# A change to a kernel

A Trainium2 kernel in raw Bass. Each change is traced through the code before it is run; then its result is given, and at the end why.

## The inputs

From the reference program:

~~~python
D_MODEL = 1024
BATCH = 1
SEQ = 512
DEPTH = 1
ATT_PATTERNS = ((128, 1), (512, 4), (2048, 16))
ATT_GROUPS = len(ATT_PATTERNS)
ATT_HEADS = 8
ATT_HEAD_DIM = 64
ATT_WIDTH = ATT_HEADS * ATT_HEAD_DIM
ATT_BLOCK = 128
RWKV_WIDTH = D_MODEL
RWKV_HEAD_DIM = 64
RWKV_HEADS = RWKV_WIDTH // RWKV_HEAD_DIM
DECAY_LORA = 64
AAA_LORA = 64
GATE_LORA = 160
D_FF = 2816
CONV_WIDTH = 3
N_BRANCHES = 2
ATT_IN = ATT_GROUPS * 3 * ATT_WIDTH
RWKV_IN = 3 * RWKV_WIDTH + DECAY_LORA + AAA_LORA + GATE_LORA
GATE_IN = N_BRANCHES * D_MODEL
N_IN = ATT_IN + RWKV_IN + GATE_IN
RMS_EPS = 1e-6
GN_EPS = 64e-5
CHUNK = 64
Q_BLOCK = 128
MLA_HEADS = 8
MLA_NOPE = 64
MLA_ROPE = 32
MLA_QK = MLA_NOPE + MLA_ROPE
MLA_V = 64
Q_LORA = 256
KV_LORA = 128
ROPE_BASE = 10000.0
CA_HEADS = 8
CA_HEAD_DIM = 64
LEFT_CHUNKS = 8
BAND = (LEFT_CHUNKS + 1) * CHUNK
MAX_REL = 256
MLA_WIDTH = MLA_HEADS * MLA_V
CA_WIDTH = CA_HEADS * CA_HEAD_DIM
N_GROUPS = 4
EXPERTS_PER_GROUP = 8
TOP_K = 2
EXPERT_FF = 256
def setup_inputs(seed=0):
    out = dict(first_inputs(seed))
    for name, value in second_inputs(seed + 1).items():
        if name != "x":
            out[name + "_2"] = value
    return out
def setup_inputs(seed=0):
    import zlib
    import numpy as np
    out = dict(_drawn_inputs(seed))
    spreads = {}
    factors = {'norm1_w': 2.967,
     'b_gate': 4.536,
     'w2': 7.34,
     'a0': 4.233,
     'k_k': 4.53,
     'k_a': 3.9,
     'lnx_w': 4.505,
     'lnx_b': 7.19,
     'conv_b': 3.769,
     'g_mix_2': 4.79,
     'g_q_2': 8.0,
     'g_kv_2': 8.0,
     'b_rg_2': 18.691,
     'b_re_2': 17.972,
     'g_final_2': 7.793,
     'g_ffn_2': 5.404}
    for name, (base, spread) in spreads.items():
        noise = np.random.default_rng([zlib.crc32(name.encode()), seed]).standard_normal(out[name].shape)
        drawn = base * np.exp(spread * noise) if base else spread * noise
        out[name] = __import__('jax').numpy.asarray(drawn.astype(out[name].dtype))
    for name, factor in factors.items():
        out[name] = (out[name] * factor).astype(out[name].dtype)
    return out
~~~

## The kernel

This version passes the check below. Parts that the changes do not touch are left out, as marked.

~~~python
from contextlib import ExitStack
import numpy as np
import concourse.bass as bass
from concourse import mybir
F32 = mybir.dt.float32
F32R = mybir.dt.float32r
I32 = mybir.dt.int32
ACT = mybir.ActivationFunctionType
ALU = mybir.AluOpType
AX = mybir.AxisListType
P = 128
T = 512
D = 1024
KT = D // P
# ... lines 15 to 22 left out
NEG = -1e30
# ... lines 24 to 34 left out
def shape_constants():
    p = np.arange(P)[:, None]
    parts = []
    at = {}
    def add(name, a):
        at[name] = (sum(x.shape[1] for x in parts), a.shape[1])
        parts.append(np.ascontiguousarray(a, dtype=np.float32))
# ... lines 42 to 94 left out
    if engine in PRODUCTS[i][1]:
# ... lines 96 to 101 left out
        self.eng, self.sem, self.n, self.off = eng, sem, 0, 0
# ... lines 103 to 106 left out
    def done(self, ins):
        self.eng.wait_ge(self.sem, self(ins))
def build(nc, a, stop=99):
    with ExitStack() as ctx:
        offset_of = {}
        def sb(name, shape, dt=F32):
            offset_of[name] = -(-nc.sbuf_base // 32) * 32
            return ctx.enter_context(nc.sbuf_tensor(name, shape, dt))
        def sem(name):
            return ctx.enter_context(nc.semaphore(name))
# ... lines 117 to 120 left out
        small = sb("small", [P, 160])
        hT = sb("hT", [P, KT, T])[:, :, :]
        arena = sb("arena", [P, 37888])
        ps = ctx.enter_context(nc.psum_tensor("ps", [P, 8, 512], F32))
        def area(at, *dims):
            n = int(np.prod(dims))
            v = arena[:, at:at + n]
            if len(dims) == 1:
                return v
            if len(dims) == 2:
                return v.rearrange("p (a b) -> p a b", b=dims[1])
            return v.rearrange("p (a b c) -> p a b c", b=dims[1], c=dims[2])
# ... lines 133 to 137 left out
        ident, ones, headones, eye64 = cst("ident"), cst("ones"), cst("headones"), cst("eye64")
        ACC = area(36608, 5, 256)
# ... lines 140 to 153 left out
        QK = area(0, 24, T)
        VT = area(12288, 4, 1536)
        masks = area(18432, 1792)
        near, every4, every16 = masks[:, 0:256], masks[:, 256:768], masks[:, 768:1280]
# ... lines 158 to 162 left out
        H_HIGH = rounded("h_high", offset_of["arena"] + 19456 * 4, KT, T)
        H1_HIGH = rounded("h1_high", offset_of["arena"] + 24320 * 4, KT, T)
        W1_HIGH = rounded("w1_high", offset_of["arena"] + 20224 * 4, 2, SLOT)
        H_LOW = rounded("h_low", offset_of["hT"], KT, T)
# ... lines 167 to 173 left out
        QA, KA = area(6656, 8, T), area(10752, 8, T)
        VA = area(14848, 4, T)
        QB, KB, VB = area(16896, 4, T), area(18944, 4, T), area(20992, 4, T)
# ... lines 177 to 184 stand in the diff
        ANG = area(31232, 4, T)
        BROW = area(33280, 640)
        merged2, gate2 = area(6656, KT, T), area(4096, 2, T)
# ... lines 188 to 195 left out
        C2S = small[:, 88:96]
        mod2 = small[:, 96:144]
# ... lines 198 to 200 left out
        SEL, F1, F2 = [area(15136 + 128 * i_, 4, 32) for i_ in range(3)]
        RK, RM = area(15520, 4, 32), area(15648, 4, 34)
        NRD, SINK = area(15844, 4), area(15848, 12)
        IDX = area(15796, 8).bitcast(mybir.dt.uint32)
        WGT, ROW0, RANK2, RANK_IN, WGT_IN = [area(15804 + 8 * i_, 8) for i_ in range(5)]
# ... lines 206 to 213 stand in the diff
        RSTD = sb("rstd", [P, T])[:, :]
        full = [sem(f"full{i}") for i in range(R)]
        half_done = sem("half_done")
        freed = {"A": sem("freed_by_act"), "D": sem("freed_by_dve")}
        act_link, dve_link, pool_link = sem("act_link"), sem("dve_link"), sem("pool_link")
# ... lines 219 to 229 left out
        stepped, state_ready = sem("stepped"), sem("state_ready")
        y_made, mean_made, var_made, g_made = sem("y_made"), sem("mean_made"), sem("var_made"), sem("g_made")
# ... lines 232 to 240 stand in the diff
        silu_c, got_bias, got_pos, got_router = sem("silu_c"), sem("got_bias"), sem("got_positions"), sem("got_router")
        bias_row, bias_out = sem("bias_row"), sem("bias_out")
# ... lines 243 to 265 left out
        def full_value(m):
            up0, up1 = FIRST["up"], FIRST["up"] + 22
            ups = sum(1 for x in range(up0, min(m, up1 - 1) + 1) if x % R == m % R)
# ... lines 269 to 273 left out
        def bc(v, n):
            return v.unsqueeze(2).broadcast_to([v.shape[0], v.shape[1], n])
        def rep(v, n):
# ... lines 277 to 316 stand in the diff
            for src, dst in ((a["consts"][:, 0:CONST_AT["near"][0]], const[:]), (a["cols"], cols[:])):
                sp.dma_start(dst, src).then_inc(got_const, 16)
            xv = a["x"].rearrange("(k p) t -> p k t", p=P)
            n = [0]
            def load(src, parts=P):
                m = n[0]
                n[0] += 1
                if m >= R:
                    sp.wait_ge(half_done, 2 * (m - R) + 2)
                size = src.shape[1] * src.shape[2]
                dst = ring[0:parts, m % R, 0:size].rearrange("p (k c) -> p k c", c=src.shape[2])
                sp.dma_start(dst, src).then_inc(full[m % R], 16)
            def wcols(w, c0, nc_=256):
                return w.rearrange("(k p) c -> p k c", p=P)[:, :, c0:c0 + nc_]
            for j in range(8):
                load(wcols(a["w_ada"], j * 256))
                if j == 1:
                    sp.dma_start(x_in, xv).then_inc(got_x, 16)
            sp.dma_start(W2A2[0:64, :], a["w2"]).then_inc(got_lora, 16)
            sp.dma_start(W2A2[64:128, :], a["a2"]).then_inc(got_lora, 16)
            def load_ada(step):
                for i in ADA_STEPS[step]:
                    if i >= 2:
                        sp.wait_ge(ada_used, i - 1)
                    name, j = ("w_ada", 8 + i // 2) if i < 32 else ("w_ada_2", (i - 32) // 2)
                    rows = a[name].rearrange("(k p) c -> p k c", p=P)[:, i % 2 * 4:i % 2 * 4 + 4]
                    sp.dma_start(ADA_TILE[i % 2], rows[:, :, j * 256:j * 256 + 256]).then_inc(ada_full[i % 2], 16)
# ... lines 344 to 355 left out
            sp.wait_ge(made, 8 * len(PRODUCTS))
            sp.wait_ge(emptD, 4 * PER_QUAD["D"])
            sp.wait_ge(emptA, 4 * PER_QUAD["A"])
            sp.dma_start(G2[:, 0, :], a["g2"][0:128, :]).then_inc(got_g2, 16)
            sp.dma_start(G2[0:32, 1, :], a["g2"][128:160, :]).then_inc(got_g2, 16)
# ... lines 361 to 368 left out
            for i, c0 in enumerate(AFTER):
                load_ada(20 + i)
                load(wcols(a["w_in"], c0))
                if i == 3:
                    sp.wait_ge(half_done, 2 * FIRST["qk"])
                    sp.dma_start(masks, a["consts"][:, CONST_AT["near"][0]:CONST_AT["near"][0] + 1792]).then_inc(got_masks, 16)
            for g in range(4):
                load(wcols(a["w_att_out"], g * 256))
            if stop < 4:
                return
# ... lines 379 to 385 stand in the diff
            def up_load(m, j):
                for g in range(2):
                    dst = ring[:, m % R, :].rearrange("p (g k c) -> p g k c", g=2, c=P)[:, g]
                    sp.dma_start(dst, upv[:, g, :, j]).then_inc(full[m % R], 8 * 2)
            with sp.Fori(0, 5) as i:
                for j in range(R):
                    m = first + j
                    sp.wait_ge(half_done, i * (2 * R) + (2 * (m - R) + 2))
                    up_load(m, bass.ds(i * (R * P) + j * P, P))
            for j in range(20, 22):
                m = first + j
                sp.wait_ge(half_done, 2 * (m - R) + 2)
# ... lines 398 to 427 left out
            sp.wait_ge(half_done, 2 * n[0])
            sp.wait_ge(rounds_ready, 1)
            rounds = sp.value_load(NRD[0:1, 0:1].bitcast(I32), min_val=1, max_val=T // SLOTS)
            with sp.Fori(0, rounds) as r:
                with sp.Fori(0, 8) as i:
                    for j in range(2):
                        pair = r * 16 + i * 2 + j
                        for part, w, c_ in ((0, gv, 256), (1, uv, 256), (2, wd, D)):
                            sp.wait_ge(*((gu_done, pair * 2 + 1), (gu_done, pair * 2 + 2), (down_made, pair + 1))[part])
# ... lines 437 to 444 left out
        def _(pe):
# ... lines 446 to 451 left out
            def half(m, hf, bank, rhs, width=P, kts=KT, out=None, start=True, stop=True, inc=1, cols_=256, slot_=None):
                w = ring[:, m % R, 0:kts * cols_].rearrange("p (k c) -> p k c", c=cols_)
                dst = ps[0:width, bank, :] if out is None else out
                for k in range(kts):
                    mm = pe.matmul(dst, w[:, k, hf * P:hf * P + width], rhs(k),
                                   start=(start and k == 0), stop=(stop and k == kts - 1))
                mm.then_inc(half_done, inc)
# ... lines 459 to 727 left out
            def token_major(phase, count):
                drain_psum(pe, phase)
                for t in range(count):
                    wl, wh = split_slot()
                    for hf in range(2):
                        hh = 2 * t + hf
                        alternate(phase, hh)
                        for tt in range(2):
                            tok = (2 * hf + tt) * P
                            for k in range(KT):
                                for i_, (w_, x_) in enumerate(((wh, H_LOW), (wl, H1_HIGH), (wh, H1_HIGH))):
                                    mm = pe.matmul(ps[:, hh % 4, tt * 256:tt * 256 + 256], x_[:, k, tok:tok + P],
                                                   w_[:, k, :], start=(k == 0 and i_ == 0), stop=(k == KT - 1 and i_ == 2))
# ... lines 741 to 744 left out
            for g in range(4):
# ... lines 746 to 749 left out
                        pe.wait_ge(freed["A"], BEFORE["at_gate"]["A"] + i - 3)
                    split_half(wl, wh, hf, i % 4)
# ... lines 752 to 819 stand in the diff
            for t in range(4):
                m = slot()
                for hf in range(2):
# ... lines 823 to 825 left out
                    half(m, hf, hh % 4, lambda k: merged[:, k, :])
# ... lines 827 to 852 left out
            for mm_ in range(4):
                for part, kts in enumerate((8, 8, 6)):
# ... lines 855 to 859 left out
                    for hf in range(2):
# ... lines 861 to 863 left out
                        for k in range(kts):
                            kt = part * 8 + k
# ... lines 866 to 900 left out
            pe.matmul(ps[:, 7, :], ones, LSQ[:, 2, :], start=True, stop=True).then_inc(lat_sum, 1)
# ... lines 902 to 904 left out
            for h in range(8):
                m = slot()
                for hf in range(2):
                    alternate("lat2", o)
                    half(m, hf, o % 4, lambda k: QL[:, k, :], width=96, kts=2)
# ... lines 910 to 915 left out
                    pe.matmul(ps[0:64, o % 4, :], w[:, hf * 64:hf * 64 + 64], KV, start=True, stop=True).then_inc(half_done, 1)
                    o += 1
# ... lines 918 to 927 stand in the diff
            for t in range(4):
                m = slot()
                for hf in range(2):
# ... lines 931 to 933 left out
                    half(m, hf, hh % 4, lambda k: merged2[:, k, :])
# ... lines 935 to 972 left out
            with pe.Fori(0, rounds) as r:
                with pe.Fori(0, 8) as i:
                    for j in range(2):
                        pair = r * 16 + i * 2 + j
                        loaded = r * 256 + i * 32 + (j * 16 + 16)
                        pe.wait_ge(xe_ready, pair * 2 + 2)
# ... lines 979 to 1015 left out
        def _(act):
# ... lines 1017 to 1031 left out
            for i, (dst, rows) in enumerate(((LOW, P), (GLO, P), (GLO2, 32))):
                act.wait_ge(half_done, 2 * FIRST["lora"] + (1, 2, 4)[i])
                act.activation(dst[0:rows], ps[0:rows, i, :], ACT.Identity,
                               scale=OMU[0:rows, 24 + i:25 + i], bias=ZERO[0:rows]).then_inc(scaled, 1)
# ... lines 1036 to 1048 left out
            for q in range(4):
# ... lines 1050 to 1058 left out
                def scale_own(i):
# ... lines 1060 to 1062 left out
                    act.activation(tmp[hf][part], ps[:, (q * 6 + i) % 4, :], ACT.Identity,
                                   scale=OMU[:, o:o + 1], bias=ZERO).then_inc(scaled, 1)
# ... lines 1065 to 1110 left out
            def gate_copy(i):
                act.wait_ge(half_done, 2 * FIRST["rw_out"] + i + 1)
                act.activation(merged[:, i, :], ps[:, GATE_BANKS[i % 2], :], ACT.Identity,
                               bias=col("b_gate", 8 + i)).then_inc(freed["A"], 1)
# ... lines 1115 to 1124 left out
            def gates(phase):
                for g in range(4):
                    for hf in range(2):
# ... lines 1128 to 1133 left out
                        act.activation(gate2[:, i % 2, :], ps[:, i % 2, :], ACT.Sigmoid, bias=ZERO).then_inc(freed["A"], 1)
# ... lines 1135 to 1139 left out
            for k in range(KT):
                act.activation(H1_HIGH[:, k, :], hT[:, k, :], ACT.Copy).then_inc(h1_high, 1)
            def cast_weights(i):
# ... lines 1143 to 1148 left out
                act.activation(W1_HIGH[:, m % 2, :], ring[:, m % R, :], ACT.Copy).then_inc(w1_high, 1)
# ... lines 1150 to 1154 left out
            for i in range(12):
                act.wait_ge(half_done, 2 * FIRST["qk"] + 2 * i + 1)
                act.activation(QK[:, 2 * i, :], ps[:, 2 * i % 4, :], ACT.Copy).then_inc(freed["A"], 1)
                cast_weights(i + 2)
            for i in range(6):
                act.wait_ge(half_done, 2 * FIRST["v"] + 2 * i + 1)
                act.activation(VT[:, 0:2, i * 256:i * 256 + 256], ps[:, 2 * i % 4, :].rearrange("p (a b) -> p a b", b=256),
                               ACT.Copy).then_inc(freed["A"], 1)
                cast_weights(i + 14)
            for i in range(8):
                act.wait_ge(half_done, 2 * FIRST["at_gate"] + i + 1)
                if i == 0:
                    act.wait_ge(ada_used, ADA_TILES)
                act.activation(att_gate[:, i, :], ps[:, i % 4, :], ACT.Sigmoid, bias=col("b_gate", i)).then_inc(freed["A"], 1)
# ... lines 1169 to 1184 stand in the diff
                        g = turn_n[0]
# ... lines 1186 to 1207 stand in the diff
            act.wait_ge(half_done, 2 * FIRST["up"])
            norm_squares(1, xT)
            norm_root(1)
            up_first = FIRST["up"]
            def weights_high(j, i=0):
                m = up_first + j
                act.wait_ge(full[m % R], full_value(m) + 32 * i)
                act.activation(W_HIGH[:, j % 2, :], ring[:, m % R, :], ACT.Copy).then_inc(w_high, 1)
            def down_weights_high(d):
# ... lines 1217 to 1220 left out
                act.activation(W_HIGH[:, d % 2, 0:size], ring[:, m % R, 0:size], ACT.Copy).then_inc(w_high, 1)
            weights_high(0)
            weights_high(1)
            for k in range(KT):
                act.wait_ge(h_piece, k + 1)
                act.activation(H_HIGH[:, k, :], hT[:, k, :], ACT.Copy).then_inc(h_high, 1)
# ... lines 1227 to 1229 left out
            def up_scale(jj, hb, cb):
                for g in range(2):
# ... lines 1232 to 1234 left out
                    act.activation(cvt[jj % 2][g], ps[:, (2 * jj + g) % 4, :], ACT.Identity,
                                   scale=up_col(2, g, jj, cb), bias=up_col(3, g, jj, cb)).then_inc(convd, 1)
# ... lines 1237 to 1269 left out
            act.activation(ANG[:, 0:2, :], ANG[:, 0:2, :], ACT.Sin, bias=ZERO).then_inc(rotated, 1)
            def psum_out(phase, o, dst, src, v):
                act.wait_ge(half_done, 2 * FIRST[phase] + v)
                act.activation(dst, src, ACT.Copy).then_inc(freed["A"], 1)
# ... lines 1274 to 1286 left out
            lg.done(act.activation(LRT[:, 0, :], ps[:, 6, :], ACT.Ln, scale=1.0 / 256, bias=EPSC))
            lg.done(act.activation(LRT[:, 1, :], ps[:, 7, :], ACT.Ln, scale=1.0 / 128, bias=EPSC))
            act.activation(LRT, LRT, ACT.Exp, scale=-0.5, bias=ZERO).then_inc(lat_root, 2)
            for o in range(0, 16, 2):
                psum_out("lat2", o, QA[0:96, o // 2, :], ps[0:96, o % 4, :], o + 1)
            for o in range(16, 24, 2):
                psum_out("lat2", o, KA[0:64, o - 16, :], ps[0:64, o % 4, :], o + 1)
# ... lines 1294 to 1301 stand in the diff
            act.wait_ge(half_done, 2 * FIRST["moe"])
            norm_squares(4, xT)
# ... lines 1304 to 1307 left out
            act.activation(rt_e, rt_e, ACT.Exp).then_inc(route_exp, 1)
            for g in range(8):
                act.wait_ge(h2_made, g + 1)
                act.activation(H2T[:, g // 2, g % 2 * 512:g % 2 * 512 + 512], ps[:, 4 + g % 2, :], ACT.Copy).then_inc(h2_ready, 1)
            act.activation(SINK[:, 0:1], ZERO, ACT.Copy).then_inc(copied["A"], 1)
            for b in range(2):
                act.activation(SINK[:, 2 + b:3 + b], ZERO, ACT.Copy).then_inc(y_stored[b], 16)
# ... lines 1315 to 1317 left out
            def tokens(value, par, hf):
                act.wait_ge(gathered, value)
                act.activation(XE[:, par, 4 * hf:4 * hf + 4].rearrange("p k s -> p (k s)"), ps[:, hf, :], ACT.Copy).then_inc(xe_ready, 1)
            tokens(1, 0, 0)
            tokens(2, 0, 1)
            with act.Fori(0, rounds) as r:
                with act.Fori(0, 8) as i:
                    for j in range(2):
                        pair = r * 16 + i * 2 + j
                        act.wait_ge(gu_done, pair * 2 + 3)
# ... lines 1328 to 1330 left out
                        act.wait_ge(down_made, pair + 2)
                        act.wait_ge(y_stored[j], r * 128 + i * 16 + 16)
                        act.activation(YO[:, j, 0:512], ps[:, 4, :], ACT.Copy).then_inc(copied["A"], 1)
                        act.wait_ge(copied["A"], pair + 2)
                        act.wait_ge(copied["D"], pair + 2)
# ... lines 1336 to 1342 left out
        def _(pool):
# ... lines 1344 to 1346 left out
            for q in range(4):
                for li, b in enumerate(LEVELS):
                    for s in range(2):
# ... lines 1350 to 1355 left out
                        pool.tensor_tensor(chunks(dst), chunks(tmp[s][5]), rep(cst(f"level{b}"), NCH), ALU.mult).then_inc(maskp, 1)
# ... lines 1357 to 1404 left out
        def _(dve):
            lk = Link(dve, dve_link)
            tt, ts, stt = dve.tensor_tensor, dve.tensor_scalar, dve.scalar_tensor_tensor
# ... lines 1408 to 1415 left out
            def add_rows(j, w, c, first):
                if first and j >= 5:
                    dve.wait_ge(columned, j - 4)
                for k in range(len(c)):
                    if first and k == 0:
                        ins = ts(ACC[:, j % 5, :], w[:, 0, :], c[0], None, ALU.mult)
                    else:
                        ins = stt(ACC[:, j % 5, :], w[:, k, :], c[k], ACC[:, j % 5, :], ALU.mult, ALU.add)
# ... lines 1424 to 1440 left out
            def norm_apply(k_norm, src, g, shift, dst, scaled_=False):
                if not scaled_:
                    norm_scale(k_norm, src, dst)
                for k in range(KT):
                    if shift is None:
                        ins = ts(dst[:, k, :], dst[:, k, :], g[:, k:k + 1], None, ALU.mult)
                    else:
                        ins = ts(dst[:, k, :], dst[:, k, :], g[:, k:k + 1], shift[:, k:k + 1], ALU.mult, ALU.add)
# ... lines 1449 to 1591 left out
            for i in range(8):
# ... lines 1593 to 1595 left out
                for k in range(2 * i - 4, 2 * i - 2) if 2 <= i < 6 else ():
                    dve.wait_ge(h1_high, k + 1)
                    tt(H_LOW[:, k, :], hT[:, k, :], H1_HIGH[:, k, :].bitcast(F32), ALU.subtract).then_inc(h1_low, 1)
# ... lines 1599 to 1611 left out
            for i in range(12):
                dve.wait_ge(half_done, 2 * FIRST["qk"] + 2 * i + 2)
                dve.tensor_copy(QK[:, 2 * i + 1, :], ps[:, (2 * i + 1) % 4, :]).then_inc(freed["D"], 1)
                low_weights(i + 2)
                ada_rest(24 + i)
            for i in range(6):
                dve.wait_ge(half_done, 2 * FIRST["v"] + 2 * i + 2)
                dve.tensor_copy(VT[:, 2:4, i * 256:i * 256 + 256],
# ... lines 1620 to 1622 left out
            for i in range(20, 22):
                low_weights(i)
# ... lines 1625 to 1674 stand in the diff
                lk.done(tt(att_gate[:, i, :], ps[:, i % 4, :], att_gate[:, i, :], ALU.mult))
                tt(merged[:, i, :], merged[:, i, :], att_gate[:, i, :], ALU.add).then_inc(freed["D"], 1)
# ... lines 1677 to 1690 left out
            for k in range(KT):
                ts(hT[:, k, :], hT[:, k, :], GAIN[:, k:k + 1], mod[:, 24 + k:25 + k], ALU.mult, ALU.add).then_inc(h_piece, 1)
            for k in range(KT):
                dve.wait_ge(h_high, k + 1)
                ins = tt(H_LOW[:, k, :], hT[:, k, :], H_HIGH[:, k, :].bitcast(F32), ALU.subtract)
            ins.then_inc(normed, 1)
            D0, H0 = BEFORE["up"]["D"], 2 * FIRST["up"]
            def up_slot(jj, cb, lbase):
                for g in range(2):
                    dst, bank = cvt[jj % 2][g], (2 * jj + g) % 4
                    dve.wait_ge(convd, 2 * cb(jj) + (g + 1) if isinstance(cb(jj), int) else cb(jj) * 2 + (g + 1))
                    stt(dst[:, 1:T], ps[:, bank, 0:T - 1], up_col(1, g, jj, cb), dst[:, 1:T], ALU.mult, ALU.add).then_inc(dve_link, 1)
                    dve.wait_ge(dve_link, lbase(g + 1))
                    stt(dst[:, 2:T], ps[:, bank, 0:T - 2], up_col(0, g, jj, cb), dst[:, 2:T], ALU.mult, ALU.add).then_inc(freed["D"], 1)
# ... lines 1705 to 1712 left out
                tt(val, sil[:, jj % 2, :], cvt[jj % 2][1], ALU.mult).then_inc(dve_link, 1)
                dve.wait_ge(dve_link, lbase(3))
                dve.tensor_copy(high, val).then_inc(dve_link, 1)
                dve.wait_ge(dve_link, lbase(4))
# ... lines 1717 to 1740 left out
            PI_ = float(np.nextafter(np.float32(np.pi), np.float32(0)))
            lk.done(dve.tensor_copy(ANG[:, 2, :], ANG[:, 3, :].bitcast(I32)))
            lk.done(ts(ANG[:, 2, :], ANG[:, 2, :], cst("freq"), None, ALU.mult))
            for i_, quarter in enumerate((0.0, 0.25)):
# ... lines 1745 to 1751 left out
                ins = ts(o_, o_, -PI_, None, ALU.max)
                if i_ == 0:
                    lk.done(ins)
                else:
                    ins.then_inc(angled, 1)
# ... lines 1757 to 1783 left out
            lk.done(dve.tensor_copy(KA[r], rep(KR[r], 8)))
            for h in range(8):
# ... lines 1786 to 1789 left out
                lk.done(tt(QA[r, h, :], QA[r, h, :], COS[r], ALU.mult))
                lk.done(tt(QA[r, h, :], QA[r, h, :], ROT[r, h % 2, :], ALU.add))
            for o in range(17, 24, 2):
                psum_out("lat2", KA[0:64, o - 16, :], ps[0:64, o % 4, :], o + 1)
            for o in (25, 27):
# ... lines 1795 to 1802 stand in the diff
            gain(mod2, 1, col("g_ffn_2", 0, 8))
            norm_apply(4, xT, GAIN, mod2[:, 24:32], hT)
# ... lines 1805 to 1808 left out
            lk.done(tt(RL, ps[:, 7, 0:144].rearrange("p (t c) -> p t c", c=36), rep(BRT, 4), ALU.add))
            LG, LE = RL[:, :, 0:4], RL[:, :, 4:36]
            red = lambda o_, i_, op: lk.done(dve.tensor_reduce(o_, i_, AX.X, op))
# ... lines 1812 to 1882 left out
            with dve.Fori(0, rounds) as r:
# ... lines 1884 to 1890 left out
                with dve.Fori(0, 8) as i:
                    for j in range(2):
                        pair = r * 16 + i * 2 + j
# ... lines 1894 to 1969 left out
~~~

## The check

Each version is built for the chip and then run in the instruction-level simulator with its race detector on. The run must end, and the outputs must be finite and agree with the reference within bounds. A version can fail by a data race, a semaphore race, a deadlock, NaN or inf, wrong values, a read of memory that it has not written, or a refusal by the build. The simulator fills memory that was never written with NaN and refuses most reads of bytes that still belong to an earlier tile. The race detector takes semaphore waits and drains, with what follows from them, as order. Queue order serves between TensorE's matmuls and transposes, except in the row-tile case below; on another engine it does not order a compute instruction's write after an earlier compute instruction's read, whatever the distance. It also counts as data races, when nothing orders them, two engines on one PSUM bank and 32-partition quadrant, reads included; two matmuls from different row tiles of one tiling mode into one bank and quadrant; and two Pool instructions in which different Q7 cores both read or both write the same 16 partitions, the cores being counted from each operand's start partition. A wait on an engine's compute instruction covers its earlier compute instructions. Most reads of SBUF or PSUM bytes last written under another tensor's name are refused, padding included.

## Change 1, to the kernel above

~~~diff
--- before.py
+++ after.py
@@ -177,8 +177,9 @@
         BT = area(23040, 8, T)
         CH = area(27136, T)
         COS, SIN = area(27648, T), area(28160, T)
-        PROB2 = ([area(28672 + i * T, T) for i in range(2)], [area(at, T) for at in (29696, 36352)],
-                 [area(30208 + i * T, T) for i in range(2)])
+        PROB2 = [[area(28672 + (2 * i + e) * T, T) for e in range(2)] for i in range(2)]
+        PROBT2 = [[area(at, T) for at in (30720, 35328)], [area(at, T) for at in (35840, 36352)]]
+        DIAG, ONORM = area(37376, 2, P), area(37632, P)
         OA, OB = area(31232, 4, T), area(33280, 4, T)
         LSQ, LRT = area(35328, 3, T), area(36864, 2, T)
         ROT = area(35328, 2, T)
@@ -206,8 +207,9 @@
         GY, GX = area(16384, 8, D), area(24576, 4, D)
         EXPERT_W = [ring[:, i, :] for i in range(R)] + [area(28672 + i * SLOT, SLOT) for i in range(2)]
         EPSC, GNC, ZERO, ONE, ZSINK = [small[:, i:i + 1] for i in range(5)]
-        NM, DEN, RD = small[:, 6:8], small[:, 8:10], small[:, 10:12]
-        PK = small[:, 12:20].rearrange("p (a b) -> p a b", b=4)
+        NM, DEN = [small[:, at:at + 4].rearrange("p (a b) -> p a b", b=2) for at in (6, 10)]
+        RD = small[:, 14:16]
+        PK = small[:, 144:160].rearrange("p (a b c) -> p a b c", b=2, c=4)
         OMU, OKA, GAIN = small[:, 20:47], small[:, 48:56], small[:, 56:64]
         PLS = [small[:, 64:72], small[:, 72:80]]
         ZERO8 = small[:, 80:88]
@@ -232,9 +234,8 @@
         y_added, centred, y_sq, y_root, y_final = [sem(n) for n in (
             "y_added", "centred", "y_squared", "y_rooted", "y_final")]
         gate_ready = sem("gate_ready")
-        scored, masked, peaked, probbed, turned, turnedS, weighed, outed, oturned, oready, recipd = [sem(n) for n in (
-            "scored", "masked", "peaked", "probbed", "turned", "turned_copied", "weighed", "outed",
-            "out_turned", "out_ready", "reciprocal_ready")]
+        scored, masked, peaked, probbed, turned, turnedS, weighed, outed, diag_made = [sem(n) for n in (
+            "scored", "masked", "peaked", "probbed", "turned", "turned_copied", "weighed", "outed", "diagonal_made")]
         h_piece, h_high, w_high, w_low = [sem(n) for n in ("h_piece", "h_high_made", "weights_high_made", "weights_low_made")]
         h1_high, h1_low, w_split, w1_high = [sem(n) for n in ("h1_high_made", "h1_low_made", "weights_split", "weights_cast")]
         convd, silud, hidd = sem("conv_scaled"), sem("silu_ready"), sem("hidden_ready")
@@ -277,40 +278,48 @@
             return v.unsqueeze(1).broadcast_to([v.shape[0], n, v.shape[1]])
         def chunks(v):
             return v.rearrange("p (c k) -> p c k", k=C)
-        units = [(qt, h) for qt in (3, 2, 1, 0) for h in range(8)]
-        PROB1 = ([area(20224 + i * 1280, 1280) for i in range(2)], [area(22784 + i * 1280, 1280) for i in range(2)],
-                 [area(25344 + i * T, T) for i in range(2)])
-        OT1 = area(26368, 4, T)
-        def parts1(unit, i):
-            qt, h = unit
-            r = slice(h % 2 * 64, h % 2 * 64 + 64)
-            k0 = max(0, qt - 1) * P
-            scores, vals, maskl = [], [], []
+        pairs = [(qt, hp) for qt in (3, 2, 1, 0) for hp in range(4)]
+        PROB1 = [[area(20224 + (2 * i + e) * 1280, 1280) for e in range(2)] for i in range(2)]
+        hflat = hT.rearrange("p k t -> p (k t)")
+        PROBT1 = [[area(25344 + e * 1280, 1280) for e in range(2)], [hflat[:, e * 1280:(e + 1) * 1280] for e in range(2)]]
+        OT1 = [hflat[:, 2560 + k * T:2560 + k * T + T] for k in range(3)] + [area(27904, T)]
+        def parts1(pair, i):
+            qt, hp = pair
+            offs, n_, maskl, vals = [], [], [], [[], []]
             for g in range(3):
-                lo, hi = (k0 if g == 0 else 0), (qt + 1) * P
-                qT, kT = QK[r, g * 8 + h // 2, qt * P:qt * P + P], QK[r, g * 8 + 4 + h // 2, lo:hi]
-                scores.append((g, [(qT, kT)], g, hi - lo))
-                m = near[:, 256 - (hi - lo):256] if g == 0 else (every4, every16)[g - 1][:, 384 - qt * P:T]
-                maskl.append(m)
-                vals += [VT[:, kt, g * T + h * 64:g * T + h * 64 + 64] for kt in range(lo // P, hi // P)]
-            return {"scores": scores, "tiles": len(vals), "values": vals, "masks": maskl,
-                    "out": slice(h * 64, h * 64 + 64), "scale": 0.125}
-        def parts_mla(unit, i):
-            qt, h = unit
+                lo, hi = (max(0, qt - 1) * P if g == 0 else 0), (qt + 1) * P
+                offs.append(sum(n_))
+                n_.append(hi - lo)
+                maskl.append(near[:, 256 - (hi - lo):256] if g == 0 else (every4, every16)[g - 1][:, 384 - qt * P:T])
+                for e in range(2):
+                    h = 2 * hp + e
+                    vals[e] += [VT[:, kt, g * T + h * 64:g * T + h * 64 + 64] for kt in range(lo // P, hi // P)]
+            scores = []
+            for g, e, bank, at in ((0, 0, 4, 0), (1, 1, 1, 0), (1, 0, 0, 0), (2, 1, 3, 0), (2, 0, 2, 0), (0, 1, 4, 256)):
+                r = slice(e * 64, e * 64 + 64)
+                q_ = QK[r, g * 8 + hp, qt * P:qt * P + P]
+                k_ = QK[r, g * 8 + 4 + hp, (qt + 1) * P - n_[g]:(qt + 1) * P]
+                scores.append((e, g, q_, k_, ps[:, bank, at:at + n_[g]], offs[g], maskl[g]))
+            return {"scores": scores, "ahead": 1, "tiles": len(vals[0]), "values": vals, "scale": 0.125}
+        def parts_mla(pair, i):
+            qt, hp = pair
             n_ = (qt + 1) * P
-            return {"scores": [(0, [(QA[0:96, h, qt * P:n_], KA[0:96, h, 0:n_])], i % 2, n_)], "tiles": qt + 1,
-                    "values": [VA[:, kt, h * 64:h * 64 + 64] for kt in range(qt + 1)],
-                    "masks": [CH[:, 384 - qt * P:T]], "out": slice(h * 64, h * 64 + 64), "scale": 96 ** -0.5}
-        def parts_band(unit, i):
-            qt, h = unit
-            n_, r = (qt + 1) * P, slice(h % 2 * 64, h % 2 * 64 + 64)
-            return {"scores": [(0, [(QB[r, h // 2, qt * P:n_], KB[r, h // 2, 0:n_])], i % 2, n_)], "tiles": qt + 1,
-                    "values": [VB[:, kt, h * 64:h * 64 + 64] for kt in range(qt + 1)],
-                    "masks": [BT[:, h, 384 - qt * P:T]], "out": slice(h * 64, h * 64 + 64), "scale": 0.125}
-        TURNED = []
-        for parts_, us_ in ((parts1, units), (parts_mla, units), (parts_band, units)):
-            for i_, u_ in enumerate(us_):
-                TURNED.append((TURNED[-1] if TURNED else 0) + -(-parts_(u_, i_)["tiles"] // 4))
+            scores = [(e, 0, QA[0:96, 2 * hp + e, qt * P:n_], KA[0:96, 2 * hp + e, 0:n_], ps[:, i % 2 * 2 + e, 0:n_], 0,
+                       CH[:, 384 - qt * P:T]) for e in range(2)]
+            vals = [[VA[:, kt, (2 * hp + e) * 64:(2 * hp + e) * 64 + 64] for kt in range(qt + 1)] for e in range(2)]
+            return {"scores": scores, "ahead": 2, "tiles": qt + 1, "values": vals, "scale": 96 ** -0.5}
+        def parts_band(pair, i):
+            qt, hp = pair
+            n_ = (qt + 1) * P
+            scores = [(e, 0, QB[e * 64:e * 64 + 64, hp, qt * P:n_], KB[e * 64:e * 64 + 64, hp, 0:n_], ps[:, i % 2 * 2 + e, 0:n_], 0,
+                       BT[:, 2 * hp + e, 384 - qt * P:T]) for e in range(2)]
+            vals = [[VB[:, kt, (2 * hp + e) * 64:(2 * hp + e) * 64 + 64] for kt in range(qt + 1)] for e in range(2)]
+            return {"scores": scores, "ahead": 2, "tiles": qt + 1, "values": vals, "scale": 0.125}
+        TURNED, SCORED = [0], [0]
+        for parts_ in (parts1, parts_mla, parts_band):
+            for i_, u_ in enumerate(pairs):
+                TURNED.append(TURNED[-1] + 2 * -(-parts_(u_, i_)["tiles"] // 4))
+                SCORED.append(SCORED[-1] + len(parts_(u_, i_)["scores"]))
         block = ctx.enter_context(nc.Block())
         @block.sync
         def _(sp):
@@ -379,7 +388,7 @@
             for g in range(4):
                 load(wcols(a["w_o"], g * 256))
                 if g == 0:
-                    sp.wait_ge(scored, len(units))
+                    sp.wait_ge(scored, SCORED[len(pairs)])
                     sp.dma_start(xT, xv).then_inc(got_x1, 16)
             upv = a["w_up"].rearrange("(k p) (g c) -> p g k c", p=P, g=2)
             first = n[0]
@@ -752,68 +761,62 @@
                 if g < 2:
                     columns_of(40 + g)
             drain_psum(pe, "at_out")
-            def attend(u0, us, parts_of, s_banks):
+            def attend(u0, parts_of, prob, probT):
                 def scores(i):
-                    if i >= s_banks:
-                        pe.wait_ge(masked, u0 + i - s_banks + 1)
-                    bank = 0
-                    for q_, ks, bk, n_ in parts_of(us[i], i)["scores"]:
-                        for t_, (l, x) in enumerate(ks):
-                            mm = pe.matmul(ps[:, bk, 0:n_], l, x, start=(t_ == 0), stop=(t_ == len(ks) - 1))
-                    mm.then_inc(scored, 1)
+                    pt = parts_of(pairs[i], i)
+                    for x, (e, g, q_, k_, out, at, mask) in enumerate(pt["scores"]):
+                        if i >= pt["ahead"]:
+                            pe.wait_ge(masked, SCORED[u0 + i - pt["ahead"]] + x + 1)
+                        if x == 5:
+                            pe.wait_ge(scored, SCORED[u0 + i] + 1)
+                        pe.matmul(out, q_, k_, start=True, stop=True).then_inc(scored, 1)
                 def turn(i):
-                    n_ = parts_of(us[i], i)["tiles"]
-                    pe.wait_ge(probbed, u0 + i + 1)
-                    for t_ in range(n_):
-                        if t_ % 4 == 0:
-                            g = turn_n[0]
-                            turn_n[0] += 1
-                            if g >= 2:
-                                pe.wait_ge(turnedS, g - 1)
-                        mm = pe.transpose(ps[:, 4 + g % 2, t_ % 4 * P:t_ % 4 * P + P],
-                                          prob[(u0 + i) % 2][:, t_ * P:t_ * P + P], ident)
-                        if t_ % 4 == 3 or t_ == n_ - 1:
-                            mm.then_inc(turned, 1)
+                    n_ = parts_of(pairs[i], i)["tiles"]
+                    for e in range(2):
+                        pe.wait_ge(probbed, 2 * (u0 + i) + e + 1)
+                        for t_ in range(n_):
+                            if t_ % 4 == 0:
+                                g = turn_n[0]
+                                turn_n[0] += 1
+                                if g >= 2:
+                                    pe.wait_ge(turnedS, g - 1)
+                            mm = pe.transpose(ps[:, 5 + g % 2, t_ % 4 * P:t_ % 4 * P + P],
+                                              prob[i % 2][e][:, t_ * P:t_ * P + P], ident)
+                            if t_ % 4 == 3 or t_ == n_ - 1:
+                                mm.then_inc(turned, 1)
                 def weigh(i):
                     u = u0 + i
-                    pe.wait_ge(turnedS, TURNED[u])
-                    if u >= 2:
-                        pe.wait_ge(outed, u - 1)
-                    vs = parts_of(us[i], i)["values"]
-                    for t_, v in enumerate(vs):
-                        mm = pe.matmul(ps[:, 6 + u % 2, 0:64], probT[u % 2][:, t_ * P:t_ * P + P], v,
-                                       start=(t_ == 0), stop=(t_ == len(vs) - 1))
+                    vs = parts_of(pairs[i], i)["values"]
+                    pe.wait_ge(turnedS, TURNED[u + 1])
+                    if u >= 1:
+                        pe.wait_ge(outed, u)
+                    n_ = len(vs[0])
+                    for t_ in range(n_):
+                        for e in range(2):
+                            pe.matmul(ps[e * 64:e * 64 + 64, 7, 0:P], vs[e][t_], probT[i % 2][e][:, t_ * P:t_ * P + P],
+                                      start=(t_ == 0), stop=(t_ == n_ - 1))
+                    pe.wait_ge(diag_made, u + 1)
+                    for e in range(2):
+                        mm = pe.matmul(ps[e * 64:e * 64 + 64, 7, P:2 * P], ones[:, 0:64], DIAG[:, e, :], start=True, stop=True)
                     mm.then_inc(weighed, 1)
-                def turn_out(i):
-                    w = (u0 + i) // 8
-                    pe.wait_ge(outed, u0 + i + 1)
-                    if w >= 1:
-                        pe.wait_ge(oready, w)
-                    for t_ in range(4):
-                        mm = pe.transpose(ps[:, 3, t_ * P:t_ * P + P], otok[w % 2][:, t_ * P:t_ * P + P], ident)
-                    mm.then_inc(oturned, 1)
                 scores(0)
-                for i in range(len(us)):
-                    if i + 1 < len(us):
+                for i in range(len(pairs)):
+                    if i + 1 < len(pairs):
                         scores(i + 1)
                     if i >= 1:
                         weigh(i - 1)
                     turn(i)
-                    if i >= 1 and (i - 1) % 8 == 7:
-                        turn_out(i - 1)
-                weigh(len(us) - 1)
-                turn_out(len(us) - 1)
+                weigh(len(pairs) - 1)
             turn_n = [0]
-            prob, probT, otok = PROB1
-            attend(0, units, parts1, 1)
-            pe.wait_ge(oready, 4)
+            attend(0, parts1, PROB1, PROBT1)
+            pe.wait_ge(outed, 16)
             for g in range(4):
                 m = slot()
                 for hf in range(2):
                     i = 2 * g + hf
                     if i >= 4:
                         pe.wait_ge(freed["D"], BEFORE["at_out"]["D"] + i - 3)
-                    half(m, hf, i % 4, lambda k: OT1[:, k, :], kts=4)
+                    half(m, hf, i % 4, lambda k: OT1[k], kts=4)
             if stop < 4:
                 return
             drain_psum(pe, "w_o")
@@ -918,10 +921,9 @@
             token_slots("lat2", o, 2, lambda k: KV, 1)
             drain_psum(pe, "mla_out")
             pe.wait_ge(band_ready, 1)
-            prob, probT, otok = PROB2
-            attend(32, units, parts_mla, 2)
-            attend(64, units, parts_band, 2)
-            pe.wait_ge(oready, 12)
+            attend(16, parts_mla, PROB2, PROBT2)
+            attend(32, parts_band, PROB2, PROBT2)
+            pe.wait_ge(outed, 48)
             gated_projection("mla_out", lambda k: OA[:, k, :], 4)
             gated_projection("band_out", lambda k: OB[:, k, :], 4)
             drain_psum(pe, "w_out2")
@@ -1169,16 +1171,17 @@
                 if i % 2 == 0:
                     cast_weights(i // 2 + 20)
             turn_n = [0]
-            def attend(u0, us, parts_of, prob, probT, OT):
-                def exps(i):
+            def attend(u0, parts_of, prob, probT):
+                def exp(i, e):
                     u = u0 + i
+                    pt = parts_of(pairs[i], i)
                     act.wait_ge(peaked, u + 1)
-                    n_ = parts_of(us[i], i)["tiles"] * P
-                    act.activation(prob[u % 2][:, 0:n_], prob[u % 2][:, 0:n_], ACT.Exp, scale=parts_of(us[i], i)["scale"],
-                                   bias=NM[:, u % 2:u % 2 + 1], accum_out=DEN[:, u % 2:u % 2 + 1]).then_inc(probbed, 1)
-                def copies(i):
+                    p_ = prob[i % 2][e][:, 0:pt["tiles"] * P]
+                    act.activation(p_, p_, ACT.Exp, scale=pt["scale"], bias=NM[:, i % 2, e:e + 1],
+                                   accum_out=DEN[:, i % 2, e:e + 1]).then_inc(probbed, 1)
+                def copies(i, e):
                     u = u0 + i
-                    n_ = parts_of(us[i], i)["tiles"]
+                    n_ = parts_of(pairs[i], i)["tiles"]
                     if u >= 2:
                         act.wait_ge(weighed, u - 1)
                     for t_ in range(0, n_, 4):
@@ -1186,22 +1189,16 @@
                         turn_n[0] += 1
                         k = min(4, n_ - t_)
                         act.wait_ge(turned, g + 1)
-                        act.activation(probT[u % 2][:, t_ * P:(t_ + k) * P], ps[:, 4 + g % 2, 0:k * P], ACT.Copy).then_inc(turnedS, 1)
-                def out_copy(i):
-                    w = (u0 + i) // 8
-                    act.wait_ge(oturned, w + 1)
-                    qt = us[i][0]
-                    act.activation(OT[:, :, qt * P:qt * P + P], ps[:, 3, :].rearrange("p (a b) -> p a b", b=P),
-                                   ACT.Copy).then_inc(oready, 1)
-                exps(0)
-                for i in range(len(us)):
-                    if i + 1 < len(us):
-                        exps(i + 1)
-                    copies(i)
-                    if i % 8 == 0 and i:
-                        out_copy(i - 1)
-                out_copy(len(us) - 1)
-            attend(0, units, parts1, PROB1[0], PROB1[1], OT1)
+                        act.activation(probT[i % 2][e][:, t_ * P:(t_ + k) * P], ps[:, 5 + g % 2, 0:k * P],
+                                       ACT.Copy).then_inc(turnedS, 1)
+                exp(0, 0)
+                exp(0, 1)
+                for i in range(len(pairs)):
+                    for e in range(2):
+                        if i + 1 < len(pairs):
+                            exp(i + 1, e)
+                        copies(i, e)
+            attend(0, parts1, PROB1, PROBT1)
             if stop < 4:
                 return
             act.wait_ge(freed["D"], BEFORE["up"]["D"])
@@ -1294,8 +1291,8 @@
             for o in (24, 26):
                 c, hf = divmod(o - 24, 2)
                 psum_out("lat2", o, VA[:, 2 * hf:2 * hf + 2, c * 256:c * 256 + 256], tok2(ps[:, o % 4, :]), o + 1)
-            attend(32, units, parts_mla, PROB2[0], PROB2[1], OA)
-            attend(64, units, parts_band, PROB2[0], PROB2[1], OB)
+            attend(16, parts_mla, PROB2, PROBT2)
+            attend(32, parts_band, PROB2, PROBT2)
             gates("mla_out")
             gates("band_out")
             act.wait_ge(freed["D"], BEFORE["moe"]["D"])
@@ -1625,50 +1622,42 @@
             dve.wait_ge(columned, ADA_TILES // 2)
             lk.done(tt(mod[:, 16:48], ps[:, 6, 0:32], col("b_ada", 16, 32), ALU.add))
             lk.done(tt(mod2, ps[:, 6, 32:80], col("b_ada_2", 0, 48), ALU.add))
-            def attend(u0, us, parts_of, prob, otok):
+            def attend(u0, parts_of, prob, OT):
                 def peaks(i):
                     u = u0 + i
-                    pt = parts_of(us[i], i)
-                    dve.wait_ge(scored, u + 1)
-                    if u >= 2:
-                        dve.wait_ge(turned, TURNED[u - 2])
-                    o = 0
-                    for g, (_, _, bk, n_) in enumerate(pt["scores"]):
-                        ins = dve.tensor_tensor_reduce(out=prob[u % 2][:, o:o + n_], in0=ps[:, bk, 0:n_], in1=pt["masks"][g],
-                                                       scale=1.0, scalar=NEG, op0=ALU.add, op1=ALU.max,
-                                                       accum_out=PK[:, u % 2, g:g + 1])
-                        o += n_
-                        if g == len(pt["scores"]) - 1:
-                            ins.then_inc(masked, 1)
-                        else:
-                            lk(ins)
-                    dve.wait_ge(masked, u + 1)
-                    if len(pt["scores"]) > 1:
-                        dve.wait_ge(dve_link, lk.n)
-                    lk.done(dve.tensor_reduce(PK[:, u % 2, 3:4], PK[:, u % 2, 0:len(pt["scores"])], AX.X, ALU.max))
-                    ts(NM[:, u % 2:u % 2 + 1], PK[:, u % 2, 3:4], -pt["scale"], None, ALU.mult).then_inc(peaked, 1)
+                    pt = parts_of(pairs[i], i)
+                    if i >= 2:
+                        dve.wait_ge(turned, TURNED[u - 1])
+                    for x, (e, g, _, _, out, at, mask) in enumerate(pt["scores"]):
+                        dve.wait_ge(scored, SCORED[u] + x + 1)
+                        dve.tensor_tensor_reduce(out=prob[i % 2][e][:, at:at + mask.shape[1]], in0=out, in1=mask,
+                                                 scale=1.0, scalar=NEG, op0=ALU.add, op1=ALU.max,
+                                                 accum_out=PK[:, i % 2, e, g:g + 1]).then_inc(masked, 1)
+                    dve.wait_ge(masked, SCORED[u + 1])
+                    peak = PK[:, i % 2, :, 0]
+                    if len(pt["scores"]) > 2:
+                        peak = PK[:, i % 2, :, 3]
+                        lk.done(dve.tensor_reduce(peak, PK[:, i % 2, :, 0:3], AX.X, ALU.max))
+                    ts(NM[:, i % 2, :], peak, -pt["scale"], None, ALU.mult).then_inc(peaked, 1)
                 def denominators(i):
-                    u = u0 + i
-                    dve.wait_ge(probbed, u + 1)
-                    lk.done(dve.reciprocal(RD[:, u % 2:u % 2 + 1], DEN[:, u % 2:u % 2 + 1]))
+                    dve.wait_ge(probbed, 2 * (u0 + i) + 2)
+                    lk.done(dve.reciprocal(RD, DEN[:, i % 2, :]))
+                    tt(DIAG, rep(ident, 2), bc(RD, P), ALU.mult).then_inc(diag_made, 1)
                 def outs(i):
-                    u = u0 + i
-                    w = u // 8
-                    pt = parts_of(us[i], i)
-                    dve.wait_ge(weighed, u + 1)
-                    if i % 8 == 0 and w >= 2:
-                        dve.wait_ge(oturned, w - 1)
-                    ts(otok[w % 2][:, pt["out"]], ps[:, 6 + u % 2, 0:64], RD[:, u % 2:u % 2 + 1], None, ALU.mult).then_inc(outed, 1)
+                    qt, hp = pairs[i]
+                    dve.wait_ge(weighed, u0 + i + 1)
+                    lk.done(dve.tensor_copy(ONORM, ps[:, 7, P:2 * P]))
+                    tt(OT[hp][:, qt * P:qt * P + P], ps[:, 7, 0:P], ONORM, ALU.mult).then_inc(outed, 1)
                 peaks(0)
-                for i in range(len(us)):
-                    if i + 1 < len(us):
+                for i in range(len(pairs)):
+                    if i + 1 < len(pairs):
                         peaks(i + 1)
                     if i >= 1:
                         outs(i - 1)
                     denominators(i)
-                outs(len(us) - 1)
+                outs(len(pairs) - 1)
             dve.wait_ge(got_masks, 16)
-            attend(0, units, parts1, PROB1[0], PROB1[2])
+            attend(0, parts1, PROB1, OT1)
             dve.wait_ge(freed["A"], BEFORE["at_out"]["A"])
             for i in range(8):
                 dve.wait_ge(half_done, 2 * FIRST["at_out"] + i + 1)
@@ -1795,8 +1784,8 @@
                 c, hf = divmod(o - 24, 2)
                 psum_out("lat2", VA[:, 2 * hf:2 * hf + 2, c * 256:c * 256 + 256], tok2(ps[:, o % 4, :]), o + 1)
             ts(ONE, ZERO, 1.0, None, ALU.add).then_inc(band_ready, 1)
-            attend(32, units, parts_mla, PROB2[0], PROB2[2])
-            attend(64, units, parts_band, PROB2[0], PROB2[2])
+            attend(16, parts_mla, PROB2, [OA[:, k, :] for k in range(4)])
+            attend(32, parts_band, PROB2, [OB[:, k, :] for k in range(4)])
             gated("mla_out", True, gate2, merged2)
             gated("band_out", False, gate2, merged2)
             residual("w_out2", mod2[:, 16:24])
~~~

### Trace

1. The hunks, in order.
- Layout 2: PROB2 becomes [parity][e] at 28672..30720. PROBT2 sits at 30720, 35328, 35840, 36352. DIAG is 37376..37632 and ONORM 37632..37760.
- small: NM 6:10, DEN 10:14, RD 14:16, PK 144:160.
- Semaphores: oturned, oready and recipd go; diag_made comes.
- Parts: 16 head pairs replace 32 units. PROB1 is 20224..25344. PROBT1 is 25344..27904 plus hT[0:2560]. OT1 is hT[2560:4096] plus 27904..28416. Score banks are 4,1,0,3,2,4. TURNED gains a leading 0, and SCORED comes.
- SP: the xT load waits `scored` ≥ SCORED[16].
- PE attend: one `scored` per matmul, transposes to banks 5/6, weighing and DIAG matmuls to bank 7.
- PE second layer: u0 = 16 and 32, then `outed` ≥ 48.
- ACT attend: exp and copies per e, copies from banks 5/6; new calls.
- DVE attend: per-score masking, DIAG, ONORM, output straight to OT; new calls.

2. Space. ONORM ends at 37760 < 37888, and PK ends at 160, the width of small. ACC (36608..37888) overlaps DIAG; its last use precedes `dve.wait_ge(columned, ADA_TILES // 2)`, which comes before attend. LRT ends at 37888 and LSQ/ROT lie under PROBT2. They are lat2 data, and PE starts behind `band_ready`, DVE's last instruction before attend.

3. Counts. parts1 has tiles 10, 8, 6, 3 for qt = 3..0, so TURNED steps are 6, 4, 4, 2 and TURNED[16] = 64. SCORED[16] = 96, [32] = 128, [48] = 160. Every score matmul increments `scored`, so the SP wait for 96 is the last layer-1 score. `probbed` counts two per pair, matching `2 * (u0 + i) + e + 1`.

4. Row tiles in parts1. e=0 reads partitions 0:64 and e=1 reads 64:128, both K=64. The order is x0 (e0, bank 4, cols 0:256), x1 (e1, bank 1), x2 (e0, bank 0), x3 (e1, bank 3), x4 (e0, bank 2), x5 (e1, bank 4, cols 256:512). x0 and x5 are different row tiles in one bank. `if x == 5: pe.wait_ge(scored, SCORED[u0 + i] + 1)` orders x5 after x0. The next pair's x0 waits `masked` ≥ SCORED[i]+1 only, which is DVE's read of this pair's x0. That read waited `scored` ≥ SCORED[i]+1, which does not cover x5. Is x5 of pair i ordered before x0 of pair i+1? For i=0, scores(1) follows scores(0) directly, and `masked` ≥ 1 covers only x0. So x5 of pair 0 (row tile 64, bank 4) and x0 of pair 1 (row tile 0, bank 4) have only queue order, which the check refuses across row tiles. This is a conflict, and step 5 looks for an earlier one in the same bank.

5. Bank 4, PE against DVE, pair 0. PE issues x0..x4 with no `masked` wait, since i=0 < ahead=1. It then waits `scored` ≥ 1, its own x0, and writes x5 into `ps[:, 4, 256:512]` on all 128 partitions. DVE runs `dve.wait_ge(scored, SCORED[u] + x + 1)` with value 1 and reads `in0=out`, which is `ps[:, 4, 0:256]`, all 128 partitions.
- Is PE's x5 after DVE's x0 read? That needs `masked` ≥ 1 before x5. PE's first wait on `masked` is in scores(1), after x5. It does not hold.
- Is DVE's x0 read after PE's x5? That needs `scored` ≥ 6; DVE waits for 1. It does not hold either.
Both accesses are released by the same increment, `scored` = 1. The columns differ, but the Trainium skill, "PSUM — Partial Sum Buffer", states that two engines on one bank and 32-partition quadrant collide even at disjoint columns, and advises guarding by bank and quadrant rather than by address. The check counts the same pairing. This is an unordered TensorE write and VectorE read of bank 4.

6. Later pairs. For pair i=1, x5 waits `masked` ≥ SCORED[0]+6 = 6, the last read of pair 0, and `scored` ≥ 7. DVE's x0 read of pair 1 produces `masked` = 7, which x5 does not wait for. The conflict repeats. A further one: x0 of pair 1 (waits `masked` ≥ 1) writes bank 4 while DVE's x5 read of pair 0 (`masked` = 6) may still run. For i=15, x5 waits `masked` ≥ 90 while the x0 read yields 91. All sixteen layer-1 pairs carry the fault.

7. Banks 0..3 in parts1. Each holds one score per pair, always from the same row tile. Write x of pair i+1 waits `masked` ≥ SCORED[i]+x+1, the read of that same bank, and the read waits its own `scored` value. These close.

8. Banks 5/6. Group g waits `turnedS` ≥ g−1, ACT's copy of group g−2 from the same bank; ACT waits `turned` ≥ g+1. DVE's reads of bank 6 for `mod` finish under `lk.done` before peaks(0), and turn(0) follows `probbed`, hence `peaked`. Ordered.

9. Bank 7. weigh(u) waits `outed` ≥ u, DVE's last read of the bank. The two e groups write partitions 0:64 and 64:128, separate quadrants, so each `start=True` clears only its own bits. The DIAG matmuls clear bits after the value groups end and leave data intact. outs reads one PSUM input per instruction after `weighed` ≥ u+1. DIAG is rewritten in denominators(i) after outs(i−1) waited `weighed` ≥ u0+i, the matmul that read it. `ones[:, 0:64]` times diag(RD) places 1/den per query column on 64 partitions, matching the transposed output.

10. hT reuse. PROBT1[1] and OT1[0:3] are written under hT's name before PE reads them, behind `turnedS` and `outed` ≥ 16. The earlier H_LOW readers are PE matmuls issued before the scores. The later write of hT by the norm lies in lines left out.

11. Second layer. Banks are i%2·2+e, and e0 and e1 never share one. With ahead=2, write x of pair i waits the read from pair i−2. At band i=0,1 no `masked` wait is made, but weigh(15) of the MLA run waited `diag_made` ≥ 32, which DVE raises after all its peaks. This part closes, and it comes after layer 1 in any case.

12. Deadlock. PE runs scores(1), turn(0), scores(2), weigh(0). DVE runs peaks(0), peaks(1), denominators(0), peaks(2). peaks(2) needs `turned` ≥ TURNED[1] = 6. turn(0) needs copies of groups 0..3. ACT runs exp(1,0), which needs `peaked` = 2 and is reachable, then copies(0,0), exp(1,1), copies(0,1). No cycle appears on the first trips, and the pattern repeats.

13. Weighing. The first fault met is step 5: PE's x5 write and DVE's x0 read in bank 4, with no order in either direction on any schedule, at the first attention pair. The row-tile conflict of step 4 and the repeats of step 6 follow and are of the same kind. Counts, operands and values otherwise hold on the printed lines. The forecast is a data race, a PSUM bank conflict on bank 4.

Verdict before the run: it fails with a data race (chance of passing: 4 in 100).

### Result

The version failed with a data race.

~~~text
PsumBankConflict: PSUM bank conflict (core 0): PE WRITE(ps) and the earlier DVE READ(ps) both use PSUM bank 4, partitions 0-31, and nothing orders them: the earlier instruction is DVE instruction #781 and engine PE is only synchronized with DVE instructions through #778.
Prior Instruction I-14809 : DVE TENSOR_TENSOR_REDUCE_ADD_MAX wait:S[scored]>=1 out=[dt.float32@arena_set+20224:[[37888, 128], [1, 256]], dt.float32@small_set+144:[[160, 128], [1, 1]]] in=[dt.float32@ps_set+2048:[[4096, 128], [1, 256]], dt.float32@arena_set+18432:[[37888, 128], [1, 256]], -1000000000000000000000000000000, 1] isa_opcode=174 verify=True op_name=TENSOR_TENSOR_REDUCE_ADD_MAX rd1_en=True subdim=0 shape=CustomDveShape.TTSS imm2=0.0 row=1 perf_max=0 stateful=False 
Current Instruction I-7679 :  PE Matmult wait:S[scored]>=1 out=[dt.float32@ps_set+2304:[[4096, 128], [1, 256]]] in=[dt.float32@arena_set+2427136:[[37888, 64], [1, 256]], dt.float32@arena_set+2425216:[[37888, 64], [1, 128]]] start_tensor_calc=True stop_tensor_calc=True tile_size=(64, 128) tile_position=(64, 0)  update:S[scored]++1
~~~

## Trying a fix

Step 5 found this fault: DVE instruction #781 reads bank 4 at `ps_set+2048`, PE's x5 writes `ps_set+2304`, and both wait for `scored` at 1. The repair here orders x5 after that read, and, for step 6, the next pair's x0 after the x5 read.

~~~diff
--- before.py
+++ after.py
@@ -767,7 +767,8 @@
                     for x, (e, g, q_, k_, out, at, mask) in enumerate(pt["scores"]):
                         if i >= pt["ahead"]:
-                            pe.wait_ge(masked, SCORED[u0 + i - pt["ahead"]] + x + 1)
+                            pe.wait_ge(masked, SCORED[u0 + i - pt["ahead"] + 1])
                         if x == 5:
                             pe.wait_ge(scored, SCORED[u0 + i] + 1)
+                            pe.wait_ge(masked, SCORED[u0 + i] + 1)
                         pe.matmul(out, q_, k_, start=True, stop=True).then_inc(scored, 1)
                 def turn(i):
~~~

x5 now follows DVE's x0 read, and x0 of the next pair follows all six reads, which also orders the row tiles both ways. The new waits add no cycle: `peaks(i)` needs `turned` only from pair i-2, and `turn(i-2)` precedes `scores(i)` on PE. The remaining risk is a fault in left-out lines or in the second layer that the stop in pair 0 hid. Chance of passing: 77 in 100.

The patched version passed the check.

The pass bears out the cause, and the patch cures the fault: both bank-4 orders now hold. Its forecast held. It gives up overlap. x5 waits for the x0 read, and each later layer-1 pair's scores wait for the last masking read of the pair before. In the second layer x0 waits one read more than its bank needs. The older `scored` wait at x5 became redundant. Neither edit was tested alone, and the patched version was not run on a chip.

## Why change 1 failed

The rule comes from the Trainium skill, "PSUM — Partial Sum Buffer": two engines on one bank and quadrant collide even at disjoint columns. In layer 1 the earlier kernel gave each score of a unit its own bank, and the next unit's matmuls waited for `masked` from the unit's last read. A chip would be exposed too: by that page, accesses overlapping in time raise a collision error, and the colliding reader mostly gets wrong data (not run on a chip).

The trace in hindsight. The forecast was right. Step 5 decided it: it named the pair in the message. The conflicts of steps 4 and 6 were not reported, as the run stopped earlier; the patched version orders them through its `masked` waits. Step 2 rested on left-out lines for the last uses of ACC and LRT, and step 10 for some of the readers of H_LOW and the later write of hT. The patched version keeps those placements and passed, which settles these doubts for the check only.

To carry over. When a change places two matmul outputs in different columns of one PSUM bank, check the waits per bank and 32-partition quadrant: each read by another engine must be ordered, in one direction or the other, against every write there, the next round's writes included, and a write must follow the last read of the data it replaces. Matmuls from different row tiles of one tiling mode into one bank and quadrant need a wait or an explicit drain between them too.
